# A change to a kernel

A Trainium2 kernel in Tile. Each change is traced through the code before it is run; then its result is given, and at the end why.

## The inputs

From the reference program:

~~~python
D_MODEL = 1024
BATCH = 1
SEQ = 256
DEPTH = 2
MEM_LEN = 256
EPS = 1e-6
NEG_INF = -1e30
FORCE_SCORE = 1e4
POOL_WIDTH = D_MODEL // 2
POOL_WINDOWS = (2, 4, 8, 16)
POOL_GROUPS = len(POOL_WINDOWS)
POOL_GROUP_DIM = POOL_WIDTH // POOL_GROUPS
DN_WIDTH = D_MODEL - POOL_WIDTH
DN_HEAD_DIM = 128
DN_HEADS = DN_WIDTH // DN_HEAD_DIM
DN_CONV = 4
DN_CHUNK = 64
A_SIZES = (POOL_WIDTH, DN_WIDTH, DN_WIDTH, DN_WIDTH, DN_WIDTH, DN_HEADS, DN_HEADS)
IN_A_COLS = POOL_WIDTH + 4 * DN_WIDTH + 2 * DN_HEADS
NSA_HEAD_DIM = 64
NSA_HEADS = D_MODEL // NSA_HEAD_DIM
NSA_GROUPS = 4
NSA_REP = NSA_HEADS // NSA_GROUPS
NSA_KV = NSA_GROUPS * NSA_HEAD_DIM
CMP_LEN = 32
CMP_STRIDE = 16
CMP_HIDDEN = 2 * NSA_HEAD_DIM
SLC_LEN = 64
SLC_TOP = 16
WINDOW = 512
NSA_QBLOCK = 32
C_SIZES = (D_MODEL, NSA_KV, NSA_KV, NSA_KV, NSA_KV, NSA_KV, NSA_KV, 3 * NSA_HEADS)
IN_C_COLS = D_MODEL + 6 * NSA_KV + 3 * NSA_HEADS
XA_HEADS = 4
XA_HEAD_DIM = D_MODEL // XA_HEADS
FF_DIM = 4 * D_MODEL
~~~

The reference program's inputs, by name, type and shape:

~~~text
x: float32 [1, 256, 1024]
mem: float32 [1, 256, 1024]
a_ln: float32 [1, 1024]
a_w_in: float32 [1, 1024, 2568]
a_pool_w: float32 [1, 4, 128, 128]
a_pool_scale: float32 [1, 512]
a_conv_w: float32 [1, 4, 1536]
a_a_log: float32 [1, 4]
a_dt_bias: float32 [1, 4]
a_o_norm: float32 [1, 128]
a_w_out: float32 [1, 1024, 1024]
c_ln: float32 [1, 1024]
c_w_in: float32 [1, 1024, 2608]
c_pe_k: float32 [1, 32, 64]
c_w1_k: float32 [1, 2048, 128]
c_w2_k: float32 [1, 128, 64]
c_pe_v: float32 [1, 32, 64]
c_w1_v: float32 [1, 2048, 128]
c_w2_v: float32 [1, 128, 64]
c_w_out: float32 [1, 1024, 1024]
xa_ln: float32 [2, 1024]
xa_mem_ln: float32 [2, 1024]
xa_wq: float32 [2, 1024, 1024]
xa_wk: float32 [2, 1024, 1024]
xa_wv: float32 [2, 1024, 1024]
xa_wo: float32 [2, 1024, 1024]
ff_ln: float32 [2, 1024]
ff_w1: float32 [2, 1024, 4096]
ff_w2: float32 [2, 4096, 1024]
final_ln: float32 [1024]
~~~

## The kernel

This version passes the check below. Parts that the changes do not touch are left out, as marked.

~~~python
import math
from contextlib import ExitStack, contextmanager
import numpy as np
import concourse.bass as bass
import concourse.tile as tile
from concourse import mybir
from concourse._compat import with_exitstack
F32 = mybir.dt.float32
F32R = mybir.dt.float32r
BF16 = mybir.dt.bfloat16
AF = mybir.ActivationFunctionType
ALU = mybir.AluOpType
AX = mybir.AxisListType
P = 128
D = 1024
KT = D // P
S = 256
NH = 4
EPS = 1e-6
NEG = -1e30
PAD = -3e38
SLOPES = [2.0 ** (-8.0 * (h + 1) / 16) for h in range(16)]
POOL_WIN = (2, 4, 8, 16)
MIX = """q0 cum kn0 kn1 kr e0 i0 e1 i1 g1 q1 inv1 v0 inv2 q2 v1 inv3 mem q3 v2 inv4 k0 v3 inv5 vn0 u0 u1 u2 pk u3 k1
k2 qn0 pw qn1 po0 inv6 po1 vn1 po2 k3 k4 k5 t1 k6 t2 po3 sh4 t3 k7 k8 t4 sh0""".split()
NSA = """sh2 kcvc w0 kskw pre0 vs gate kb0 kb1 q0 pre1 vw kb2 ck kb3 t0 t1 s0 w1 k0 q1 cv s1 v0 k1 s2 k2 v1 v2 s3 k3
t2 k4 s4 v3 s5 t3 v4 s6 v5 v6 s7 k5 k6 k7 v7 k8""".split()
XA = """sh2 v1 q0 q1 scale s0 q2 sh3 s1 p0 v2 s2 sh0 v3 p1 v4 o0 q3 p2 s3 o1 o2 p3 half o3""".split()
LARGE = 5
AHEAD = 150
WARM = 16
EVAC = 250
URGENT = 400
GAINS = ["a_ln", "xa_ln0", "ff_ln0", "c_ln", "xa_ln1", "ff_ln1", "xa_mem_ln0", "xa_mem_ln1"]
VEC = {}
_n = 0
for _name, _w in [(g, KT) for g in GAINS] + [
    ("pool_scale", 4), ("conv_w", 48), ("a_log", 4), ("dt_bias", 4), ("pe_k", 16), ("pe_v", 16),
    ("w2_k", P), ("w2_v", 64), ("o_norm", P),
]:
    VEC[_name] = (_n, _w)
    _n += _w
NVEC = _n
CST = {}
_n = 0
for _name, _w in [("ident", P), ("U", P), ("ident32", 32), ("masks", 5 * 32), ("inv", 64), ("anyok", 1)]:
    CST[_name] = (_n, _w)
    _n += _w
NCST = _n
# ... lines 50 to 56 left out
def trunk(ctx: ExitStack, tc: tile.TileContext, A, out, upto=99):
    nc = tc.nc
    pe, act, dve, pool = nc.tensor, nc.scalar, nc.vector, nc.gpsimd
    const = ctx.enter_context(tc.tile_pool(name="const", bufs=1))
    wraw = ctx.enter_context(tc.tile_pool(name="wraw", bufs=4))
    wspl = ctx.enter_context(tc.tile_pool(name="wspl", bufs=5))
    hpool = ctx.enter_context(tc.tile_pool(name="hpool", bufs=16))
    kvp = ctx.enter_context(tc.tile_pool(name="kvp", bufs=8))
    tiny = ctx.enter_context(tc.tile_pool(name="tiny", bufs=4))
    psA = ctx.enter_context(tc.tile_pool(name="psA", bufs=4, space=bass.MemoryType.PSUM))
    psB = ctx.enter_context(tc.tile_pool(name="psB", bufs=2, space=bass.MemoryType.PSUM))
    psT = ctx.enter_context(tc.tile_pool(name="psT", bufs=2, space=bass.MemoryType.PSUM))
    uid = [0]
    def nm(s):
        uid[0] += 1
        return f"{s}_{uid[0]}"
    def acc():
        return psA.tile([P, 512], F32, tag="acc", name=nm("acc"))
    def mb():
        return psB.tile([P, 512], F32, tag="mb", name=nm("mb"))
    def tp():
        return psT.tile([P, 512], F32, tag="tp", name=nm("tp"))
    phase = []
    def gt(tag, bufs, n=512, dt=F32):
        return phase[-1].tile([P, n], dt, tag=tag, name=nm(tag), bufs=bufs)
    @contextmanager
    def in_phase(name):
        with tc.tile_pool(name=name, bufs=1) as p:
            phase.append(p)
            yield
            phase.pop()
    def small(shape, tag, bufs=4):
        return tiny.tile(shape, F32, tag=tag, name=nm(tag), bufs=bufs)
    def f(ap):
        return ap.bitcast(F32)
    def b3(ap, n):
        return ap.rearrange("p (a b) -> p a b", b=n)
    xs = [[const.tile([P, 512], F32, name=f"x{t}{n}") for n in range(2)] for t in range(2)]
    cst = const.tile([P, NCST], F32, name="cst")
    vec = const.tile([P, NVEC], F32, name="vec")
    first = {}
    def early(name, i, n=1024, tag=None):
        if tag:
            t = wspl.tile([P, 1040], F32R, tag=tag, name=nm("early")).bitcast(F32)
        else:
            t = wraw.tile([P, 1040], F32, tag="raw", name=nm("raw"))
        nc.sync.dma_start(t[:, :n], A[name][i])
        first[name, i] = t
    early("xT", 0, 1028, "hi")
    early("a_ba", 0, 528)
    early("a_ba", 1, 528)
    early("xT", 1, 1028, "lo")
    early("a_ba", 2, 528)
    early("a_ba", 3, 528)
    early("a_k", 0, tag="hi")
    nc.sync.dma_start(cst[:, :P], A["cst"][:, :P])
    for t in range(2):
        nc.sync.dma_start(xs[t][0], A["x"][t, 0])
    for t in range(2):
        nc.sync.dma_start(xs[t][1], A["x"][t, 1])
    early("a_k", 1, tag="lo")
    nc.sync.dma_start(vec, A["vec"])
    nc.sync.dma_start(cst[:, P:], A["cst"][:, P:])
    memT = const.tile([P, KT, S], F32, name="memT")
    wz = memT[:, 0].bitcast(BF16)
    dve.memset(wz, 0.0)
    wp = mb()
    for _ in range(WARM):
        pe.matmul(wp, wz[:, :P], wz, start=True, stop=True)
    def C(name):
        o, w = CST[name]
        return cst[:, o:o + w]
    def V(name):
        o, w = VEC[name]
        return vec[:, o:o + w]
    ident = C("ident")
    U = C("U")
    mhalf = const.tile([P, 8], F32, name="mhalf")
    pool.memset(mhalf, -0.5)
    def wload(name, i, n=1024):
        if (name, i) in first:
            return first[name, i]
        raw = wraw.tile([P, 1040], F32, tag="raw", name=nm("raw"))
        nc.sync.dma_start(raw[:, :n], A[name][i])
        return raw
    share = [0, 0]
    def run(order, step):
        for s in order:
            if s.startswith("sh"):
                share[0] = int(s[2:])
            else:
                step[s]()
    def wsplit(name, i, n=1024):
        share[1] += 1
        lo_eng = pool if share[0] and share[1] % share[0] == 0 else dve
        raw = wload(name, i, n)
        hi = wspl.tile([P, 1040], F32R, tag="hi", name=nm("hi"))
        lo = wspl.tile([P, 1040], F32R, tag="lo", name=nm("lo"))
        with tc.high_priority(offset=AHEAD):
            act.activation(hi[:, :n], raw[:, :n], AF.Copy)
            lo_eng.tensor_sub(lo[:, :n], raw[:, :n], f(hi[:, :n]))
        return hi, lo
    def wunit(name, i, n=2048):
        for j in range(2):
            yield wsplit(name, 2 * i + j, n // 2)
    def mm3(ps, s, m, start, stop):
        (sh, sl), (mh, ml) = s, m
        pe.matmul(ps, sh, mh, start=start, stop=False)
        pe.matmul(ps, sh, ml, start=False, stop=False)
        pe.matmul(ps, sl, mh, start=False, stop=stop)
    def block_b(hT, name, i, evac, alloc=mb):
        hi, lo = wsplit(name, i)
        ps = alloc()
        h3, l3 = b3(hi[:, :1024], P), b3(lo[:, :1024], P)
        for k in range(KT):
            mm3(ps[:, :S], (h3[:, k], l3[:, k]), hT[k], k == 0, k == KT - 1)
        evac(i, ps[:, :S])
    def pair_b(hT, name, i, evac, alloc=mb):
        us = [wsplit(name, i + j) for j in range(2)]
        ps = [alloc() for _ in range(2)]
        for n in range(2):
            for (hi, lo), p in zip(us, ps):
                h3, l3 = b3(hi[:, :1024], P), b3(lo[:, :1024], P)
                for k in range(4 * n, 4 * n + 4):
                    mm3(p[:, :S], (h3[:, k], l3[:, k]), hT[k], k == 0, k == KT - 1)
        for j in range(2):
            evac(i + j, ps[j][:, :S])
    def dense_a(hT, name, c, ncols, evac, alloc, pieces=None, ready=None):
        pieces = pieces or [(0, ncols)]
        ps = [[alloc() for _ in pieces] for _ in range(2)]
        for kh in range(2):
            if ready:
                ready(kh)
            for j, (hi, lo) in enumerate(wunit(name, 2 * c + kh, 4 * ncols)):
                h3, l3 = b3(hi[:, :2 * ncols], ncols), b3(lo[:, :2 * ncols], ncols)
                for t in range(2):
                    for q, (o, w) in enumerate(pieces):
                        for k2 in range(2):
                            k = 4 * kh + 2 * j + k2
                            s = tuple(a[:, t * P:(t + 1) * P] for a in hT[k])
                            mm3(ps[t][q][:, :w], s, (h3[:, k2, o:o + w], l3[:, k2, o:o + w]), k == 0, k == KT - 1)
        for t in range(2):
            for q, (o, w) in enumerate(pieces):
                evac(t, q, ps[t][q][:, :w])
    def hpair():
        return (hpool.tile([P, S], F32R, tag="hh", name=nm("hh")), hpool.tile([P, S], F32R, tag="hl", name=nm("hl")))
    def evac_hl(src, dst, scale=1.0):
        hi, lo = dst
        act.activation(hi, src, AF.Copy, scale=scale)
        if isinstance(scale, float) and scale == 1.0:
            dve.tensor_sub(lo, src, f(hi))
        else:
            dve.scalar_tensor_tensor(lo, src, scale, f(hi), op0=ALU.mult, op1=ALU.subtract)
    def transposes(src, gain):
        def half(n):
            res = []
            for k0 in (4 * n, 4 * n + 2):
                ps = tp()
                for j in range(2):
                    for t in range(2):
                        pe.transpose(ps[:, j * S + t * P:j * S + (t + 1) * P], src(t, k0 + j), ident)
                for j in range(2):
                    d = hpair()
                    evac_hl(ps[:, j * S:(j + 1) * S], d, V(gain)[:, k0 + j:k0 + j + 1])
                    res.append(d)
            return res
        return half
    def x_block(t, k):
        return xs[t][k // 4][:, (k % 4) * P:(k % 4 + 1) * P]
    junk = const.tile([P, 512], BF16, name="junk")
    def sumsq(src, accum):
        act.activation(junk[:, :src.shape[-1]], src, AF.Square, accum_out=accum)
    def rsqrt_into(dst, src, eps, n):
        w = dst.shape[-1]
        dve.tensor_scalar(dst, src, 1.0 / n, eps, op0=ALU.mult, op1=ALU.add)
        pool.tensor_tensor(dst, dst, mhalf[:, :w], op=ALU.pow)
    def row_rstd(get):
        ss = small([P, 4], "ss")
        for t in range(2):
            for n in range(2):
                sumsq(get(t, n), ss[:, 2 * n + t:2 * n + t + 1])
        r = small([P, 2], "rstd")
        dve.tensor_add(r, ss[:, 0:2], ss[:, 2:4])
        rsqrt_into(r, r, EPS, D)
        return r
    def across(r, dst):
        ps = tp()
        for t in range(2):
            pe.matmul(ps[:, t * P:(t + 1) * P], r[:, t:t + 1].to_broadcast([P, P]), ident, start=True, stop=True)
        with tc.high_priority(offset=URGENT):
            act.activation(dst, ps[:, :S], AF.Copy)
        return dst
    def final_acc():
        return [[acc() for _ in range(2)] for _ in range(2)]
    def acc_unit(a, n, unit, yT, k0, first, last, ts=(0, 1)):
        hi, lo = unit
        h3, l3 = b3(hi[:, :1024], 512), b3(lo[:, :1024], 512)
        for t in ts:
            for k2 in range(2):
                k = k0 + k2
                s = tuple(z[:, t * P:(t + 1) * P] for z in yT[k])
                mm3(a[n][t], s, (h3[:, k2], l3[:, k2]), first and k2 == 0, last and k2 == 1)
    def x_add(a, n, scale=None):
        for t in range(2):
            if scale is None:
                dve.tensor_add(xs[t][n], a[n][t], xs[t][n])
            else:
                dve.scalar_tensor_tensor(xs[t][n], a[n][t], scale[:, t:t + 1], xs[t][n], op0=ALU.mult, op1=ALU.add)
    def mem_load():
        mm = [[kvp.tile([P, 528], F32, tag="vw", name=nm("mem"))[:, :512] for _ in range(2)] for _ in range(2)]
        for t in range(2):
            for n in range(2):
                nc.sync.dma_start(mm[t][n], A["mem"][t, n])
        for n in range(2):
            nc.sync.dma_start(memT[:, 4 * n:4 * n + 4], A["memT"][n])
        r = row_rstd(lambda t, n: mm[t][n])
        mb_ = across(r, kvp.tile([P, 528], F32, tag="vw", name=nm("mrb"))[:, :S])
        for k0 in range(0, KT, 2):
            dve.tensor_tensor(memT[:, k0:k0 + 2], memT[:, k0:k0 + 2], mb_.unsqueeze(1).to_broadcast([P, 2, S]), op=ALU.mult)
    def mem_hT(l):
        res = []
        for k in range(KT):
            d = hpair()
            evac_hl(memT[:, k], d, V(f"xa_mem_ln{l}")[:, k:k + 1])
            res.append(d)
        return res
    def kkw(dt=F32R):
        return kvp.tile([P, 512], dt, tag="kk", name=nm("kk"))
    def kvw():
        return kvp.tile([P, 528], F32R, tag="vw", name=nm("vw"))
    def mem_k(l, kT):
        mT = []
        def ev(i, ps):
            w = kkw()
            kT[i] = (w[:, :S], w[:, S:])
            with tc.high_priority(offset=EVAC):
                evac_hl(ps, kT[i])
        yield lambda: mT.extend(mem_hT(l))
        for i in range(8):
            yield lambda i=i: block_b(mT, f"xa_wk{l}", i, ev)
    def mem_v(l, v):
        mT = []
        yield lambda: mT.extend(mem_hT(l))
        def head(h):
            ps = [mb() for _ in range(2)]
            for j, (hi, lo) in enumerate(wunit(f"xa_wv{l}", h)):
                h3, l3 = b3(hi[:, :1024], S), b3(lo[:, :1024], S)
                for t in range(2):
                    for k2 in range(4):
                        k = 4 * j + k2
                        s = tuple(z[:, t * P:(t + 1) * P] for z in mT[k])
                        mm3(ps[t][:, :S], s, (h3[:, k2], l3[:, k2]), k == 0, k == KT - 1)
            for t in range(2):
                w = kvw()
                v[t, h] = (w[:, :S], w[:, S:2 * S])
                with tc.high_priority(offset=EVAC):
                    evac_hl(ps[t][:, :S], v[t, h])
        for h in range(4):
            yield lambda h=h: head(h)
    def mixer0():
        hT = []
        def tokens(n):
            xt = first["xT", n]
            for k in range(4):
                d = hpair()
                with tc.high_priority(offset=AHEAD):
                    evac_hl(xt[:, k * S:(k + 1) * S], d, xt[:, 1024 + k:1025 + k])
                hT.append(d)
        rr, s2, bn, mv = (small([P, w], f"n0_{i}", 1) for i, w in enumerate((2, 2, 12, 2)))
        rb = gt('rb', 1, S)
        def norm():
            for n in range(2):
                sumsq(xs[0][n], s2[:, n:n + 1])
                dve.bn_stats(bn[:, 6 * n:6 * n + 6], xs[1][n])
            dve.tensor_add(s2[:, 0:1], s2[:, 0:1], s2[:, 1:2])
            dve.tensor_scalar(rr[:, 0:1], s2[:, 0:1], 1.0 / D, EPS, op0=ALU.mult, op1=ALU.add)
            dve.bn_aggr(mv, bn)
            dve.scalar_tensor_tensor(mv[:, 1:2], mv[:, 0:1], mv[:, 0:1], mv[:, 1:2], op0=ALU.mult, op1=ALU.add)
            dve.tensor_scalar_add(rr[:, 1:2], mv[:, 1:2], EPS)
            pool.tensor_tensor(rr, rr, mhalf[:, :2], op=ALU.pow)
        conv = {}
        def conv_silu(which, h, ps):
            w = V("conv_w")[:, (which * 4 + h) * 4:(which * 4 + h) * 4 + 4]
            ct = gt('ct', 4)
            xp, c = ct[:, :S], ct[:, S:2 * S]
            with tc.high_priority(offset=EVAC):
                dve.tensor_tensor(xp, ps, rb, op=ALU.mult)
                act.activation(c, xp, AF.Copy, scale=w[:, 3:4])
            for j in (2, 1, 0):
                dve.scalar_tensor_tensor(c[:, 3 - j:], xp[:, :S - 3 + j], w[:, j:j + 1], c[:, 3 - j:], op0=ALU.mult, op1=ALU.add)
            th = xp
            act.activation(th, c, AF.Tanh, scale=0.5)
            key = (which, h // 2)
            if key not in conv:
                conv[key] = gt('cv', 6)
            dst = conv[key][:, (h % 2) * S:(h % 2 + 1) * S]
            dve.scalar_tensor_tensor(dst, th, 1.0, c, op0=ALU.add, op1=ALU.mult)
        def cT(which, h, t):
            o = (h % 2) * S + t * P
            return conv[(which, h // 2)][:, o:o + P]
        def hs(h):
            return slice(h * P, (h + 1) * P)
        onh = gt('onh', 1, P)
        GO = [gt('GO', 2) for _ in range(2)]
        ba = small([P, 2, 8], "ba", 1)
        def gate_half(t, ps, o):
            ct = gt('ct', 4)
            z, th = ct[:, :S], ct[:, S:]
            with tc.high_priority(offset=EVAC):
                act.activation(z, ps, AF.Copy, scale=rr[:, t:t + 1])
            act.activation(th, z, AF.Tanh, scale=0.5)
            dve.scalar_tensor_tensor(GO[t][:, o:o + S], th, 1.0, z, op0=ALU.add, op1=ALU.mult)
        def ev_ba(t, q, ps):
            with tc.high_priority(offset=EVAC):
                dve.tensor_scalar(ba[:, t], ps[:, 0:8], rr[:, t:t + 1], None, op0=ALU.mult)
            gate_half(t, ps[:, 8:264], 0)
        def ev_gate(t, q, ps):
            gate_half(t, ps, S)
            pool.tensor_tensor(b3(GO[t], P), b3(GO[t], P), onh.unsqueeze(1).to_broadcast([P, 4, P]), op=ALU.mult)
        held = []
        dense_a(hT, "a_ba", 0, 264, lambda *a: held.append(a), acc, ready=tokens)
        pair_b(hT, "a_k", 0, lambda i, ps: held.append((i, ps)), acc)
        with tc.high_priority(offset=URGENT):
            norm()
        across(rr, rb)
        for a in held:
            ev_ba(*a) if len(a) == 3 else conv_silu(1, *a)
        dve.tensor_scalar(onh, V("o_norm"), 0.5, None, op0=ALU.mult)
        sh = [P, 2, 4]
        beta, y, e, u1, ln, ld, ea = (small(sh if s != "ea" else [P, 4], s, 1) for s in ("beta", "y", "e", "u1", "ln", "ld", "ea"))
        act.activation(beta, ba[:, :, 0:4], AF.Exp, scale=-1.0)
        dve.tensor_tensor(y, ba[:, :, 4:8], V("dt_bias").unsqueeze(1).to_broadcast(sh), op=ALU.add)
        act.activation(e, y, AF.Abs)
        act.activation(e, e, AF.Exp, scale=-1.0)
        act.activation(ea, V("a_log"), AF.Exp)
        dve.tensor_scalar_add(u1, e, 1.0)
        act.activation(ln, u1, AF.Ln)
        dve.scalar_tensor_tensor(e, u1, -1.0, e, op0=ALU.add, op1=ALU.subtract)
        dve.reciprocal(u1, u1)
        dve.tensor_tensor(e, e, u1, op=ALU.mult)
        dve.tensor_tensor(ln, ln, e, op=ALU.subtract)
        dve.scalar_tensor_tensor(ln, y, 0.0, ln, op0=ALU.max, op1=ALU.add)
        dve.scalar_tensor_tensor(ld, ln, -1.0, ea.unsqueeze(1).to_broadcast(sh), op0=ALU.mult, op1=ALU.mult)
        dve.tensor_scalar_add(beta, beta, 1.0)
        dve.reciprocal(beta, beta)
        for i in (2, 3):
            block_b(hT, "a_k", i, lambda i, ps: conv_silu(1, i, ps))
        def blocks(name, ids, which):
            return [lambda i=i: block_b(hT, name, i, lambda i, ps: conv_silu(which, i, ps)) for i in ids]
        gc, egc, ela = (small(sh, s, 1) for s in ("gc", "egc", "ela"))
        ssk, ssq, rk2, rk, sA, sV, sK = (small(sh, s, 1) for s in ("ssk", "ssq", "rk2", "rk", "sA", "sV", "sK"))
        def cum():
            pg = tp()
            for t in range(2):
                pe.matmul(pg[:, 4 * t:4 * t + 4], U, ld[:, t], start=True, stop=True)
            dve.tensor_copy(gc, b3(pg[:, :8], 4))
            act.activation(egc, gc, AF.Exp)
        pk = []
        def k_nat(t):
            ps = tp()
            for h in range(4):
                pe.transpose(ps[:, hs(h)], cT(1, h, t), ident)
            for h in range(4):
                sumsq(ps[:, hs(h)], ssk[:, t, h:h + 1])
            kn = gt('pk', 2)
            dve.tensor_copy(kn, ps)
            pk.append(kn)
        def k_norm():
            dve.tensor_scalar_add(rk2, ssk, 4 * EPS)
            dve.reciprocal(sA, rk2)
            dve.tensor_tensor(sA, sA, beta, op=ALU.mult)
            pool.tensor_tensor(rk.rearrange("p a b -> p (a b)"), rk2.rearrange("p a b -> p (a b)"), mhalf, op=ALU.pow)
            dve.tensor_tensor(sK, sA, egc, op=ALU.mult)
            dve.scalar_tensor_tensor(sV, rk, 0.5, beta, op0=ALU.mult, op1=ALU.mult)
        E, AT, qe = [], [], []
        def e_mat(t):
            bc = acc()
            for h in range(4):
                pe.matmul(bc[:, hs(h)], ld[:, t, h:h + 1].to_broadcast([P, P]), U, start=True, stop=True)
            kk = acc()
            for h in range(4):
                pe.matmul(kk[:, hs(h)], cT(1, h, t), cT(1, h, t), start=True, stop=True)
# ... lines 439 to 449 left out
            else:
                qe.append(gt('qe', 1))
                act.activation(qe[0], bc, AF.Exp)
            E.append(am)
            AT.append(et)
        def pk_scale():
            for t, w in ((0, ela), (1, sK)):
                pool.tensor_tensor(b3(pk[t], P), b3(pk[t], P), w[:, t].unsqueeze(2).to_broadcast([P, 4, P]), op=ALU.mult)
        def heads(ps, lhs, rhs):
            for h in range(4):
                pe.matmul(ps[:, hs(h)], lhs[:, hs(h)], rhs[:, hs(h)], start=True, stop=True)
        T, B, Am = [], [], []
        def blocks32(ps, lhs, rhs):
            for q in range(4):
                for h in range(4):
                    o, c = slice(32 * q, 32 * q + 32), slice(32 * h, 32 * h + 32)
                    pe.matmul(ps[o, c], lhs[o, c], rhs[o, c], start=True, stop=True)
        def inv0(t):
# ... lines 468 to 478 left out
            T_ = gt('T', 2)
            dve.tensor_tensor(b3(T_[:, :P], 32), C("ident32").unsqueeze(1).to_broadcast([P, 4, 32]), a4[:, 0], op=ALU.subtract)
            B_ = gt('bc', 2, P)
            dve.transpose(B_, T_[:, :P])
            T.append(T_)
            B.append(B_)
            Am.append(am)
        def inv(l):
            ys = []
            for t in range(2):
                yp = acc()
                blocks32(yp, Am[t][:, l * P:(l + 1) * P], B[t])
                ys.append(gt('Y', 2))
                act.activation(ys[t][:, :P], yp[:, :P], AF.Copy)
            for t in range(2):
                dp = acc()
                blocks32(dp, T[t], ys[t])
                dve.tensor_tensor(B[t], B[t], dp[:, :P], op=ALU.subtract)
# ... lines 497 to 499 left out
        def expand():
            for t in range(2):
                Bf.append(gt('B', 2))
                pool.memset(Bf[t], 0.0)
                for q in range(4):
                    o = slice(32 * q, 32 * q + 32)
                    if t:
                        pool.tensor_copy(b3(Bf[t], P)[o, :, o], b3(B[t], 32)[o])
                    else:
                        act.activation(b3(Bf[t], P)[o, :, o], b3(B[t], 32)[o], AF.Copy)
        def inv_large(l):
# ... lines 511 to 517 left out
            for t in range(2):
                yp = acc()
                for o in os:
                    for h in range(4):
# ... lines 522 to 525 left out
                Y = gt('Y', 2)
                for o in os:
                    act.activation(Y[o:o + w, :n], yp[o:o + w, :n], AF.Copy)
                ys.append(Y)
            for t in range(2):
                dp = acc()
                for o in os:
                    for h in range(4):
# ... lines 534 to 544 left out
        yT = [None] * 8
        def pool_block(g, ps):
            win = POOL_WIN[g]
            ub, a, b = (pmt(g, i) for i in range(3))
            with tc.high_priority(offset=EVAC):
                dve.tensor_tensor(ub[:, :S], ps, rb, op=ALU.mult)
            act.activation(a[:, 16:], ub[:, :S], AF.Copy)
            pool.memset(a[:, :16], 0.0)
            pool.memset(b[:, :16], 0.0)
            sft = 1
            while sft < win:
                pool.tensor_tensor(b[:, 16:], a[:, 16:], a[:, 16 - sft:16 + S - sft], op=ALU.add)
                a, b = b, a
                sft *= 2
            c = b[:, 16:]
            pool.tensor_tensor(c[:, :16], a[:, 16:32], C("inv")[:, g * 16:(g + 1) * 16], op=ALU.mult)
            pool.tensor_tensor(c[:, :16], c[:, :16], ub[:, :16], op=ALU.subtract)
            dve.scalar_tensor_tensor(c[:, 16:], a[:, 32:], 1.0 / win, ub[:, 16:S], op0=ALU.mult, op1=ALU.subtract)
# ... lines 563 to 565 left out
        def pmt(g, i):
            if (g, i) not in pm_tiles:
                w = kvp.tile([P, 528], F32, tag="vw", name=nm("pm"))
                pm_tiles[g, i] = w[:, :272]
            return pm_tiles[g, i]
        pw_ = {}
        def pool_load():
            pw_[0] = kvp.tile([P, 528], F32, tag="vw", name=nm("pw"))
            nc.sync.dma_start(pw_[0][:, :512], A["pool_w"])
        def pool_out(g):
            po = mb()
            pe.matmul(po[:, :S], pw_[0][:, hs(g)], pool_c[g], start=True, stop=True)
            yT[g] = hpair()
            evac_hl(po[:, :S], yT[g], V("pool_scale")[:, g:g + 1])
        vn = []
        def v_nat(t):
            ps = tp()
            for h in range(4):
                pe.transpose(ps[:, hs(h)], cT(2, h, t), ident)
            v_ = gt('e', 2)
            dve.tensor_tensor(b3(v_, P), b3(ps, P), sV[:, t].unsqueeze(2).to_broadcast([P, 4, P]), op=ALU.mult)
            vn.append(v_)
        def q_nat(t):
            ps = tp()
            for h in range(4):
                pe.transpose(ps[:, hs(h)], cT(0, h, t), ident)
            for h in range(4):
                sumsq(ps[:, hs(h)], ssq[:, t, h:h + 1])
            kq = acc()
            for h in range(4):
                pe.matmul(kq[:, hs(h)], cT(1, h, t), cT(0, h, t), start=True, stop=True)
            dve.tensor_tensor(AT[t], kq, AT[t], op=ALU.mult)
            if t == 1:
                for h in range(0, 4, 2):
                    q2 = b3(conv[0, h // 2], S)[:, :, P:]
                    pool.tensor_tensor(b3(qe[0], P)[:, h:h + 2], q2, b3(qe[0], P)[:, h:h + 2], op=ALU.mult)
        qn2 = small(sh, "qn2", 1)
        def out_norm(t, po):
            ms = small([P, 4], "oms", 2)
            for h in range(4):
                sumsq(po[:, hs(h)], ms[:, h:h + 1])
            dve.scalar_tensor_tensor(ms, ms, 1.0 / 128, qn2[:, t], op0=ALU.mult, op1=ALU.add)
            pool.tensor_tensor(ms, ms, mhalf[:, :4], op=ALU.pow)
            yn = gt('Y', 2)
            for h in range(4):
                dve.scalar_tensor_tensor(yn[:, hs(h)], po[:, hs(h)], ms[:, h:h + 1], GO[t][:, hs(h)], op0=ALU.mult, op1=ALU.mult)
            return yn
        def out_t(t, yn):
            ps = tp()
            for h in range(4):
                pe.transpose(ps[:, hs(h)], yn[:, hs(h)], ident)
            for h in range(4):
                hi, lo = yT[4 + h]
                evac_hl(ps[:, hs(h)], (hi[:, t * P:(t + 1) * P], lo[:, t * P:(t + 1) * P]))
        late = {}
        def tail1():
            dve.tensor_scalar(qn2, ssq, EPS * 128.0, 4 * EPS * EPS * 128.0, op0=ALU.mult, op1=ALU.add)
            pu = acc()
            heads(pu, Bf[0], vn[0])
            late["v0"] = gt("al", 2, 5 * P)[:, :512]
            dve.tensor_copy(late["v0"], pu)
            pw = acc()
            heads(pw, pk[1], Bf[1])
            late["nw"] = gt("T", 2)
            act.activation(late["nw"], pw, AF.Copy, scale=-1.0)
        def tail2():
            pS = acc()
            heads(pS, pk[0], late["v0"])
            late["S1"] = gt("al", 2, 5 * P)[:, :512]
            act.activation(late["S1"], pS, AF.Copy)
            po = acc()
            heads(po, AT[0], late["v0"])
            late["y0"] = out_norm(0, po)
        def tail3():
            pv = acc()
            for h in range(4):
                pe.matmul(pv[:, hs(h)], Bf[1][:, hs(h)], vn[1][:, hs(h)], start=True, stop=False)
                pe.matmul(pv[:, hs(h)], late["nw"][:, hs(h)], late["S1"][:, hs(h)], start=False, stop=True)
            late["v1"] = gt("T", 2)
            dve.tensor_copy(late["v1"], pv)
        def tail4():
            for h in range(4):
                yT[4 + h] = hpair()
            out_t(0, late["y0"])
            po = acc()
            for h in range(4):
                pe.matmul(po[:, hs(h)], qe[0][:, hs(h)], late["S1"][:, hs(h)], start=True, stop=False)
                pe.matmul(po[:, hs(h)], AT[1][:, hs(h)], late["v1"][:, hs(h)], start=False, stop=True)
            late["y1"] = out_norm(1, po)
        K0 = {}
        step = {"cum": cum, "kr": k_norm, "pk": pk_scale, "mem": mem_load, "g1": lambda: dense_a(hT, "a_gate", 0, 256, ev_gate, acc), "pw": pool_load,
                "t1": tail1, "t2": tail2, "t3": tail3, "t4": tail4}
        for s, fs in (("q", blocks("a_q", range(4), 0)), ("v", blocks("a_v", range(4), 2)),
                      ("u", [lambda i=i: block_b(hT, "a_u", i, pool_block) for i in range(4)]),
                      ("po", [lambda g=g: pool_out(g) for g in range(4)]), ("k", mem_k(0, K0)),
                      ("inv", [lambda i=i: (inv if i < LARGE else inv_large)(i) for i in range(7)])):
            step.update((f"{s}{i}", f_) for i, f_ in enumerate(fs))
        for s, f_ in (("kn", k_nat), ("e", e_mat), ("i", inv0), ("qn", q_nat), ("vn", v_nat)):
            step.update((f"{s}{t}", lambda t=t, f_=f_: f_(t)) for t in range(2))
        run(MIX, step)
        last = lambda: out_t(1, late["y1"])
        return yT, K0, last
    def proj_half(a, name, yT, kh, last):
        for n in range(2):
            for j, u in enumerate(wunit(name, 2 * kh + n)):
                acc_unit(a, n, u, yT, 4 * kh + 2 * j, kh == 0 and j == 0, last and j == 1)
    def boundary(a, last_mm, gain, scale=None):
        hT = []
        half = transposes(x_block, gain) if gain else None
        for n in range(2):
            last_mm(n)
            with tc.high_priority(offset=URGENT):
                x_add(a, n, scale)
                if half:
                    hT += half(n)
        return hT
    def out_proj(name, yT, gain, mid=None):
        a = final_acc()
        proj_half(a, name, yT, 0, False)
        if mid:
            mid()
        def last(n):
            for j, u in enumerate(wunit(name, 2 + n)):
                acc_unit(a, n, u, yT, 4 + 2 * j, False, j == 1)
        return boundary(a, last, gain)
    def xattn(l, hT, K, Vm, bv, gain):
        sc = small([P, 2], "sc")
        def scale():
            r = row_rstd(lambda t, n: xs[t][n])
            dve.tensor_scalar(sc, r, 1.0 / 16, None, op0=ALU.mult)
        oT = [None] * 8
        qT = [None] * 8
        PT = [None] * 4
        def ev(i, ps):
            q = gt('q', 6, 512, F32R)
            qT[i] = (q[:, :S], q[:, S:])
            with tc.high_priority(offset=EVAC):
                evac_hl(ps, qT[i])
        def wq(h):
            for i in (2 * h, 2 * h + 1):
                block_b(hT, f"xa_wq{l}", i, ev)
        def scores(h):
            prs = []
            for t in range(2):
                ps = acc()
                for k in range(2):
                    s = tuple(z[:, t * P:(t + 1) * P] for z in qT[2 * h + k])
# ... lines 713 to 719 left out
                dve.tensor_scalar(pr, pr, rs, None, op0=ALU.mult)
                prs.append(pr)
            PT[h] = prs
        def probs_t(h):
            pt = tp()
            for t in range(2):
                for m in range(2):
                    pe.transpose(pt[:, m * S + t * P:m * S + (t + 1) * P], PT[h][t][:, m * P:(m + 1) * P], ident)
            PT[h] = (gt('PT', 6, 512, F32R), gt('PT', 6, 512, F32R))
            evac_hl(pt, PT[h])
        def out_(h):
            ph, pl = PT[h]
            for dv in range(2):
                ps = tp()
                for m in range(2):
                    s = tuple(z[:, dv * P:(dv + 1) * P] for z in Vm[m, h])
                    mm3(ps[:, :S], s, (ph[:, m * S:(m + 1) * S], pl[:, m * S:(m + 1) * S]), m == 0, m == 1)
                oT[2 * h + dv] = hpair()
                evac_hl(ps[:, :S], oT[2 * h + dv])
        a = []
        def first_half():
            a.extend(final_acc())
            proj_half(a, f"xa_wo{l}", oT, 0, False)
        step = {"scale": scale, "half": first_half}
        for s, f_ in (("q", wq), ("s", scores), ("p", probs_t), ("o", out_)):
            step.update((f"{s}{i}", lambda i=i, f_=f_: f_(i)) for i in range(4))
        step.update((f"v{i}", f_) for i, f_ in enumerate(bv))
        run(XA, step)
        def last(n):
            for j, u in enumerate(wunit(f"xa_wo{l}", 2 + n)):
                acc_unit(a, n, u, oT, 4 + 2 * j, False, j == 1)
        return boundary(a, last, gain)
    def mlp(l, hT, gain, end=False):
        r2 = small([P, 2], "r2")
        NG = 8
        ys = {}
        def up(g):
            ys[g] = []
            def ev(i, ps):
                rs = gt('rs', 6)
                rl, sq = rs[:, :S], rs[:, S:]
                hi, lo = hpair()
                with tc.high_priority(offset=EVAC):
                    act.activation(rl, ps, AF.Relu)
                    act.activation(hi, rl, AF.Square)
                pool.tensor_tensor(sq, rl, rl, op=ALU.mult)
                dve.tensor_sub(lo, sq, f(hi))
                ys[g].append((hi, lo))
            name = f"ff_w1{l}"
            pair_b(hT, name, 4 * g, ev)
            for i in (2, 3):
                block_b(hT, name, 4 * g + i, ev, tp)
        a = [None]
        def down(g, n):
            for j, u in enumerate(wunit(f"ff_w2{l}", 2 * g + n)):
                acc_unit(a[0], n, u, ys[g], 2 * j, g == 0 and j == 0, g == NG - 1 and j == 1)
        up(0)
        a[0] = final_acc()
        r = row_rstd(lambda t, n: xs[t][n])
        dve.tensor_tensor(r2, r, r, op=ALU.mult)
        fl = []
        for g in range(1, NG):
            if end and g == NG - 1:
                fl = [gt('fl', 2) for _ in range(2)]
                for n in range(2):
# ... lines 785 to 788 left out
        if end:
            return finish(a[0], [list(wunit(f"ff_w2{l}", 2 * (NG - 1) + n)) for n in range(2)], ys[NG - 1], r2, fl)
        return boundary(a[0], lambda n: down(NG - 1, n), gain, r2)
    def finish(a, us, yT, scale, fl):
        ss = small([P, 6], "fss", 1)
        rt = small([P, 4], "frt", 1)
        for t in range(2):
            pieces = [(0, 0, 512), (1, 0, 512)] if t == 0 else [(0, 0, 512), (1, 0, 256), (1, 256, 256)]
            prod = []
            for i, (n, o, w) in enumerate(pieces):
                c = slice(o, o + w)
                ps = mb()[:, c] if o else a[n][t][:, c]
                for j, (hi, lo) in enumerate(us[n]):
                    h3, l3 = b3(hi[:, :1024], 512), b3(lo[:, :1024], 512)
                    for k2 in range(2):
                        s = tuple(z[:, t * P:(t + 1) * P] for z in yT[2 * j + k2])
                        mm3(ps, s, (h3[:, k2, c], l3[:, k2, c]), o > 0 and j == 0 and k2 == 0, j == 1 and k2 == 1)
                x = xs[t][n][:, c]
                with tc.high_priority(offset=URGENT):
                    if w < 512 and o == 0:
                        x_ = xs[t][n]
                        dve.scalar_tensor_tensor(x_, a[n][t], scale[:, t:t + 1], x_, op0=ALU.mult, op1=ALU.add)
                    else:
                        dve.scalar_tensor_tensor(x, ps, scale[:, t:t + 1], x, op0=ALU.mult, op1=ALU.add)
                    sumsq(x, ss[:, 3 * t + i:3 * t + i + 1])
                if o == 0:
                    prod.append((gt('o', 4), n))
                dve.scalar_tensor_tensor(prod[-1][0][:, c], x, D ** 0.5, fl[n][:, c], op0=ALU.mult, op1=ALU.mult)
                if i == len(pieces) - 2:
                    dve.tensor_scalar(rt[:, t:t + 1], ss[:, 3 * t:3 * t + 1], D * EPS, None, op0=ALU.add)
                    if i:
# ... lines 820 to 832 left out
    def nsa(hT, gain, mid):
# ... lines 834 to 839 left out
        def proj2(name):
            def ev(t, q, ps):
                for i in range(2):
                    d = gt('z', 8)
                    src = b3(ps[:, i * 256:(i + 1) * 256], 64).unsqueeze(2).to_broadcast([P, 4, 2, 64])
                    act.activation(d.rearrange("p (g a d) -> p g a d", g=4, a=2), src, AF.Copy, scale=r[:, t:t + 1])
                    nat[name[2 * i:2 * i + 2], t] = d
            dense_a(hT, "c_" + name, 0, 512, ev, acc)
        KH = [kvw() for _ in range(4)]
        KL = [kvw() for _ in range(4)]
        CV = []
        def comp_pre(which):
            s = "kv"[which]
            Ev = gt('z', 8)
# ... lines 854 to 868 left out
        pre, w1 = {}, {}
        def w1_load(which):
            w1[which] = [kkw(F32) for _ in range(4)]
            for i in range(4):
                nc.sync.dma_start(w1[which][i], A["c_w1_" + "kv"[which]][i])
        def compress(which, Dk, w1, outs):
            ps = tp()
            for l2 in range(16):
                w3 = b3(w1[l2 // 4], P)
                pe.matmul(ps[:, :60], w3[:, l2 % 4], Dk[l2 // 8][:, l2 % 8], start=l2 == 0, stop=l2 == 15)
            th = gt('s60', 2, 64)[:, :60]
            act.activation(th, ps[:, :60], AF.Tanh, scale=0.5)
            for o in outs:
                dve.scalar_tensor_tensor(o, b3(th, 15), 1.0, b3(ps[:, :60], 15), op0=ALU.add, op1=ALU.mult)
        def comp_k():
            hp = gt('s60', 2, 64)
            pool.memset(hp, 0.0)
            compress(0, pre[0], w1[0], [b3(hp, 16)[:, :, :15]])
            ps = tp()
            pe.matmul(ps[:, :64], V("w2_k"), hp, start=True, stop=True)
            for g in range(4):
                evac_hl(ps[:, g * 16:(g + 1) * 16], (KH[g][:, 256:272], KL[g][:, 256:272]), 0.5)
# ... lines 891 to 904 left out
        def k_build(g):
            ps = tp()
            for i, nt in enumerate([("kw", 1), ("kw", 0), ("ks", 0), ("ks", 1)]):
                pe.transpose(ps[:, i * P:(i + 1) * P], nat[nt][:, g * P:(g + 1) * P], ident)
            for i in range(2):
                d = slice(272 * i, 272 * i + 256)
                evac_hl(ps[:, i * 256:(i + 1) * 256], (KH[g][:, d], KL[g][:, d]))
        gate = small([P, 2, 48], "gate", 1)
        vv = [gt('vv', 2) for _ in range(2)]
        def ev_vsgl(t, q, ps):
            act.activation(vv[t][:, :256], ps[:, :256], AF.Copy, scale=r[:, t:t + 1])
            dve.tensor_scalar(gate[:, t], ps[:, 256:304], r[:, t:t + 1], -1.0, op0=ALU.mult, op1=ALU.mult)
        def ev_vw(t, q, ps):
            act.activation(vv[t][:, 256:512], ps, AF.Copy, scale=r[:, t:t + 1])
        def gates():
            act.activation(gate, gate, AF.Exp)
            dve.tensor_scalar_add(gate, gate, 1.0)
            dve.reciprocal(gate, gate)
            dve.tensor_scalar(b3(gate[:, 0], 3)[:, :, 0], b3(gate[:, 0], 3)[:, :, 0], C("anyok"), None, op0=ALU.mult)
# ... lines 924 to 927 left out
        qn = {}
        def ev_q(c):
            def ev(t, q, ps):
                d = gt('qd', 3)
                dve.scalar_tensor_tensor(d, ps, r[:, t:t + 1], (qr0, qr1)[c], op0=ALU.mult, op1=ALU.mult)
                for i in range(2):
                    s = gt('qn', 4, 512, F32R)
                    s4 = s.rearrange("p (h a d) -> p h a d", h=4, a=2)
                    d3 = b3(d[:, i * 256:(i + 1) * 256], 64)
                    act.activation(s4[:, :, 0], d3, AF.Copy)
                    dve.tensor_sub(s4[:, :, 1], d3, f(s4[:, :, 0]))
                    qn[2 * c + i, t] = s
            return ev
        qs = {}
        ek = {}
        def q_t(g):
            for t in range(2):
                ps = tp()
                for h in range(4):
                    pe.transpose(ps[:, h * P:(h + 1) * P], f(qn[g, t][:, h * P:(h + 1) * P]), ident)
                qs[g, t] = gt('qs', 4, 512, F32R)
                act.activation(qs[g, t], ps, AF.Copy)
# ... lines 950 to 1033 left out
        step = {"kcvc": lambda: proj2("kcvc"), "kskw": lambda: proj2("kskw"), "gate": gates,
                "vs": lambda: dense_a(hT, "c_vsgl", 0, 304, ev_vsgl, acc),
                "vw": lambda: dense_a(hT, "c_vw", 0, 256, ev_vw, acc), "ck": comp_k, "cv": comp_v,
                "q0": lambda: dense_a(hT, "c_q", 0, 512, ev_q(0), acc), "q1": lambda: dense_a(hT, "c_q", 1, 512, ev_q(1), mb)}
        for s, f_, w in (("w", w1_load, 2), ("pre", comp_pre, 2), ("kb", k_build, 4), ("t", q_t, 4), ("s", scores, 8), ("v", values, 8)):
# ... lines 1039 to 1042 left out
    def mid():
        last()
        bv[0]()
# ... lines 1046 to 1049 left out
        hT = out_proj("a_w_out", yT, "xa_ln0" if upto > 1 else None, mid)
# ... lines 1051 to 1074 left out
    def tiles(x):
        return np.ascontiguousarray(x.reshape(2, P, 2, 512).transpose(0, 2, 1, 3))
    r["x"] = tiles(g["x"][0])
    r["mem"] = tiles(g["mem"][0])
    def halves(x):
        return x.T.reshape(2, 4, P, S).transpose(0, 2, 1, 3).reshape(2, P, 1024)
    r["xT"] = np.concatenate([halves(g["x"][0]), g["a_ln"][0].reshape(2, 4, P).transpose(0, 2, 1)], 2)
    r["memT"] = halves(g["mem"][0]).reshape(2, P, 4, S)
    def ua(w):
        n = w.shape[1]
        return w.reshape(-1, 2, P, n).transpose(0, 2, 1, 3).reshape(-1, P, 2 * n)
    def ub(w):
        n = w.shape[1]
        return w.reshape(KT, P, n // P, P).transpose(2, 1, 0, 3).reshape(-1, P, 1024)
    def uo(w):
        k = w.shape[0]
        return w.reshape(k // 512, 2, 2, P, 2, 512).transpose(0, 4, 1, 3, 2, 5).reshape(-1, P, 1024)
    def uv(w):
        return w.reshape(2, 4, P, 4, 256).transpose(3, 0, 2, 1, 4).reshape(-1, P, 1024)
# ... lines 1094 to 1116 left out
    def put(name, a):
        o, n = VEC[name]
        v[:, o:o + n] = a
    def part(x):
        return x.reshape(-1, P).T
# ... lines 1122 to 1139 left out
    def putc(name, a):
        o, n = CST[name]
        c[:, o:o + n] = a
# ... lines 1143 to 1153 left out
    def dist(t, keys):
        d = t * P + q - keys[None]
        return np.where(d >= 0, -d, NEG)
    def cmp(t):
        return np.concatenate([dist(t, np.arange(15) * 16 + 31), np.full((P, 1), PAD)], 1)
    lo, hi = np.arange(P), np.arange(P) + P
# ... lines 1160 to 1169 left out
def kernel(**inputs):
# ... lines 1171 to 1175 left out
    for name, a in packed.items():
        arrays[f"in_{name}_dram"] = a
        args[name] = nc.dram_tensor(f"in_{name}_dram", a.shape, F32, kind="ExternalInput").ap()
    o = nc.dram_tensor("out_0_dram", (2, 2, P, 512), F32, kind="ExternalOutput").ap()
# ... lines 1180 to 1185 left out
~~~

## The check

Each version is built for the chip and then run in the instruction-level simulator with its race detector on. The run must end, and the outputs must be finite and agree with the reference within bounds. A version can fail by a data race, a semaphore race, a deadlock, NaN or inf, wrong values, a read of memory that it has not written, or a refusal by the build. The simulator fills memory that was never written with NaN and refuses most reads of bytes that still belong to an earlier tile. Tile gives a tile its slot at its first write; tiles of one tag take their slots in the order in which the code first writes them, while other ready work may be reordered; a deadlock over slots is found when the kernel is built. The race detector takes semaphore waits and drains, with what follows from them, as order. Queue order serves between TensorE's matmuls and transposes, except in the row-tile case below; on another engine it does not order a compute instruction's write after an earlier compute instruction's read, whatever the distance. It also counts as data races, when nothing orders them, two engines on one PSUM bank and 32-partition quadrant, reads included; two matmuls from different row tiles of one tiling mode into one bank and quadrant; and two Pool instructions in which different Q7 cores both read or both write the same 16 partitions, the cores being counted from each operand's start partition. A wait on an engine's compute instruction covers its earlier compute instructions. Most reads of SBUF or PSUM bytes last written under another tensor's name are refused, padding included.

## Change 1, to the kernel above

~~~diff
--- before.py
+++ after.py
@@ -21,8 +21,9 @@
 PAD = -3e38
 SLOPES = [2.0 ** (-8.0 * (h + 1) / 16) for h in range(16)]
 POOL_WIN = (2, 4, 8, 16)
-MIX = """q0 cum kn0 kn1 kr e0 i0 e1 i1 g1 q1 inv1 v0 inv2 q2 v1 inv3 mem q3 v2 inv4 k0 v3 inv5 vn0 u0 u1 u2 pk u3 k1
-k2 qn0 pw qn1 po0 inv6 po1 vn1 po2 k3 k4 k5 t1 k6 t2 po3 sh4 t3 k7 k8 t4 sh0""".split()
+MIX = """f8 kn0 cum f2 kn1 f2 e0 kr f2 e1 f6 i0 i1 f5 inv1 f3 inv2 f3 inv3 f3 inv4 f3 inv5 f4 vn0 inv6 f4 vn1 t1 f3
+qn0 pk f2 t2 f3 t3 f3 qn1 t4 f99""".split()
+FILL = "g1 v0 mem v1 k0 v2 k1 v3 k2 q0 k3 q1 k4 q2 k5 q3 u0 u1 u2 pw u3 k6 po0 po1 k7 po2 po3 k8".split()
 NSA = """sh2 kcvc w0 kskw pre0 vs gate kb0 kb1 q0 pre1 vw kb2 ck kb3 t0 t1 s0 w1 k0 q1 cv s1 v0 k1 s2 k2 v1 v2 s3 k3
 t2 k4 s4 v3 s5 t3 v4 s6 v5 v6 s7 k5 k6 k7 v7 k8""".split()
 XA = """sh2 v1 q0 q1 scale s0 q2 sh3 s1 p0 v2 s2 sh0 v3 p1 v4 o0 q3 p2 s3 o1 o2 p3 half o3""".split()
@@ -164,12 +165,17 @@
         pe.matmul(ps, sh, mh, start=start, stop=False)
         pe.matmul(ps, sh, ml, start=False, stop=False)
         pe.matmul(ps, sl, mh, start=False, stop=stop)
-    def block_b(hT, name, i, evac, alloc=mb):
-        hi, lo = wsplit(name, i)
+    def block_b(hT, name, i, evac, alloc=mb, unit=None):
+        for _ in block_g(hT, name, i, evac, alloc, unit):
+            pass
+    def block_g(hT, name, i, evac, alloc=mb, unit=None):
+        hi, lo = unit or wsplit(name, i)
         ps = alloc()
         h3, l3 = b3(hi[:, :1024], P), b3(lo[:, :1024], P)
         for k in range(KT):
             mm3(ps[:, :S], (h3[:, k], l3[:, k]), hT[k], k == 0, k == KT - 1)
+            if k % 2 and k < KT - 1:
+                yield
         evac(i, ps[:, :S])
     def pair_b(hT, name, i, evac, alloc=mb):
         us = [wsplit(name, i + j) for j in range(2)]
@@ -181,7 +187,10 @@
                     mm3(p[:, :S], (h3[:, k], l3[:, k]), hT[k], k == 0, k == KT - 1)
         for j in range(2):
             evac(i + j, ps[j][:, :S])
-    def dense_a(hT, name, c, ncols, evac, alloc, pieces=None, ready=None):
+    def dense_a(*a, **k):
+        for _ in dense_g(*a, **k):
+            pass
+    def dense_g(hT, name, c, ncols, evac, alloc, pieces=None, ready=None):
         pieces = pieces or [(0, ncols)]
         ps = [[alloc() for _ in pieces] for _ in range(2)]
         for kh in range(2):
@@ -195,6 +204,7 @@
                             k = 4 * kh + 2 * j + k2
                             s = tuple(a[:, t * P:(t + 1) * P] for a in hT[k])
                             mm3(ps[t][q][:, :w], s, (h3[:, k2, o:o + w], l3[:, k2, o:o + w]), k == 0, k == KT - 1)
+                    yield
         for t in range(2):
             for q, (o, w) in enumerate(pieces):
                 evac(t, q, ps[t][q][:, :w])
@@ -293,7 +303,7 @@
                 evac_hl(ps, kT[i])
         yield lambda: mT.extend(mem_hT(l))
         for i in range(8):
-            yield lambda i=i: block_b(mT, f"xa_wk{l}", i, ev)
+            yield lambda i=i, f_=block_b: f_(mT, f"xa_wk{l}", i, ev)
     def mem_v(l, v):
         mT = []
         yield lambda: mT.extend(mem_hT(l))
@@ -371,17 +381,22 @@
                 dve.tensor_scalar(ba[:, t], ps[:, 0:8], rr[:, t:t + 1], None, op0=ALU.mult)
             gate_half(t, ps[:, 8:264], 0)
         def ev_gate(t, q, ps):
+            if t == 0:
+                dve.tensor_scalar(onh, V("o_norm"), 0.5, None, op0=ALU.mult)
             gate_half(t, ps, S)
             pool.tensor_tensor(b3(GO[t], P), b3(GO[t], P), onh.unsqueeze(1).to_broadcast([P, 4, P]), op=ALU.mult)
         held = []
-        dense_a(hT, "a_ba", 0, 264, lambda *a: held.append(a), acc, ready=tokens)
-        pair_b(hT, "a_k", 0, lambda i, ps: held.append((i, ps)), acc)
-        with tc.high_priority(offset=URGENT):
+        with tc.manual_schedule(engines={mybir.EngineType.Activation, mybir.EngineType.DVE}):
+            dense_a(hT, "a_ba", 0, 264, lambda *a: held.append(a), acc, ready=tokens)
+            us = [wsplit("a_k", 0)]
             norm()
-        across(rr, rb)
+            us.append(wsplit("a_k", 1))
+        for i in range(2):
+            block_b(hT, "a_k", i, lambda i, ps: held.append((i, ps)), acc, us[i])
+            if i == 0:
+                across(rr, rb)
         for a in held:
             ev_ba(*a) if len(a) == 3 else conv_silu(1, *a)
-        dve.tensor_scalar(onh, V("o_norm"), 0.5, None, op0=ALU.mult)
         sh = [P, 2, 4]
         beta, y, e, u1, ln, ld, ea = (small(sh if s != "ea" else [P, 4], s, 1) for s in ("beta", "y", "e", "u1", "ln", "ld", "ea"))
         act.activation(beta, ba[:, :, 0:4], AF.Exp, scale=-1.0)
@@ -402,7 +417,7 @@
         for i in (2, 3):
             block_b(hT, "a_k", i, lambda i, ps: conv_silu(1, i, ps))
         def blocks(name, ids, which):
-            return [lambda i=i: block_b(hT, name, i, lambda i, ps: conv_silu(which, i, ps)) for i in ids]
+            return [lambda i=i: block_g(hT, name, i, lambda i, ps: conv_silu(which, i, ps)) for i in ids]
         gc, egc, ela = (small(sh, s, 1) for s in ("gc", "egc", "ela"))
         ssk, ssq, rk2, rk, sA, sV, sK = (small(sh, s, 1) for s in ("ssk", "ssq", "rk2", "rk", "sA", "sV", "sK"))
         def cum():
@@ -653,16 +668,38 @@
                 pe.matmul(po[:, hs(h)], AT[1][:, hs(h)], late["v1"][:, hs(h)], start=False, stop=True)
             late["y1"] = out_norm(1, po)
         K0 = {}
-        step = {"cum": cum, "kr": k_norm, "pk": pk_scale, "mem": mem_load, "g1": lambda: dense_a(hT, "a_gate", 0, 256, ev_gate, acc), "pw": pool_load,
-                "t1": tail1, "t2": tail2, "t3": tail3, "t4": tail4}
-        for s, fs in (("q", blocks("a_q", range(4), 0)), ("v", blocks("a_v", range(4), 2)),
-                      ("u", [lambda i=i: block_b(hT, "a_u", i, pool_block) for i in range(4)]),
-                      ("po", [lambda g=g: pool_out(g) for g in range(4)]), ("k", mem_k(0, K0)),
-                      ("inv", [lambda i=i: (inv if i < LARGE else inv_large)(i) for i in range(7)])):
-            step.update((f"{s}{i}", f_) for i, f_ in enumerate(fs))
-        for s, f_ in (("kn", k_nat), ("e", e_mat), ("i", inv0), ("qn", q_nat), ("vn", v_nat)):
+        def filler():
+            def whole(f_):
+                f_()
+                return
+                yield
+            steps = {"g1": lambda: dense_g(hT, "a_gate", 0, 256, ev_gate, acc), "pw": lambda: whole(pool_load), "mem": lambda: whole(mem_load)}
+            for s, fs in (("q", blocks("a_q", range(4), 0)), ("v", blocks("a_v", range(4), 2)),
+                          ("u", [lambda i=i: block_g(hT, "a_u", i, pool_block) for i in range(4)]),
+                          ("po", [lambda g=g: whole(lambda: pool_out(g)) for g in range(4)]),
+                          ("k", [lambda f_=f_, i=i: f_(f_=block_g) if i else whole(f_) for i, f_ in enumerate(mem_k(0, K0))])):
+                steps.update((f"{s}{i}", f_) for i, f_ in enumerate(fs))
+            for s in FILL:
+                yield from steps[s]()
+                filled.add(s)
+                yield
+        filled = set()
+        rest = filler()
+        def after(s, f_):
+            while s not in filled:
+                next(rest)
+            f_()
+        step = {"cum": cum, "kr": k_norm, "pk": pk_scale, "t1": tail1, "t2": tail2, "t3": tail3, "t4": tail4}
+        step.update((f"inv{i}", lambda i=i: (inv if i < LARGE else inv_large)(i)) for i in range(7))
+        step.update((f"f{n}", lambda n=n: [next(rest, None) for _ in range(n)]) for n in range(100))
+        for s, f_ in (("kn", k_nat), ("e", e_mat), ("i", inv0)):
             step.update((f"{s}{t}", lambda t=t, f_=f_: f_(t)) for t in range(2))
-        run(MIX, step)
+        for s, f_, of in (("qn", q_nat, "q3"), ("vn", v_nat, "v3")):
+            step.update((f"{s}{t}", lambda t=t, f_=f_, of=of: after(of, lambda: f_(t))) for t in range(2))
+        with tc.manual_schedule(engines={mybir.EngineType.PE}):
+            run(MIX, step)
+            for _ in rest:
+                pass
         last = lambda: out_t(1, late["y1"])
         return yT, K0, last
     def proj_half(a, name, yT, kh, last):
~~~

### Trace

1. Hunks, in order.
 - `MIX` is rewritten with `fN` entries; `FILL` is new. This fixes the trace order of the mixer steps.
 - `block_b` becomes a wrapper over the generator `block_g`, which yields after k=1, 3, 5. It touches one `hi`/`lo` pair and one PSUM tile.
 - `dense_a` becomes a wrapper over `dense_g`, which yields after each `t` of each unit.
 - `mem_k` takes `f_=block_b` (`mb`, `kk`).
 - `ev_gate` now writes `onh`. The opening runs under `manual_schedule` on Activation and DVE, and `across` moves between the two `a_k` blocks (`acc`, `tp`, `hi`, `lo`).
 - `blocks` returns generators.
 - `step` is rebuilt with `filler`, `after` and `rest`, and PE runs under `manual_schedule`.

2. `block_g`: do the matmul groups stay whole? For k=0..7, `start` holds at k=0 and `stop` at k=7, with yields after 1, 3, 5. Other steps run between the parts, so another group could disturb the bank. The `mb` users in the mixer (`block_g`, `pool_out`) are all reached through the single generator `rest`, one after another, and inserted steps write `tp` or `acc` tiles. Two live PSUM tiles do not share a bank, so no foreign `start` clears the bits. The loop in `block_b` drains the generator, so `evac` still runs.

3. Opening, slots of `hi` (5). First writes: xT0, raw a_k0, ba0, ba1, ba2, then ba3, a_k0, a_k1. ba3 can take xT0's slot, which is free after `tokens(0)`; the next two need releases by the ba matmuls or the a_k0 split. Could manual ACT/DVE order block this? The matmuls on ba0 need only hT[0..1] and the split of ba0, both earlier. The `lo` tag has xT1 and raw a_k1 in front: ba3 lo follows `tokens(1)`, which frees xT1, and the a_k pair takes slots that the ba matmuls give back. No cycle.

4. `norm` and `across`: `rr` is written on DVE and then by Pool's pow before `across(rr, rb)` is traced; `rb` is written before `held` is evacuated by `conv_silu`. The four `acc` tiles (2 for a_ba, 2 for a_k) stay until then, and `across` uses `tp`, so it does not need one of them. `onh` is written at t=0 of `ev_gate`, before its first Pool read in the same call. `V("o_norm")` is loaded early. Closed.

5. Filler counts, in `next` calls. g1 takes 8 yields and one after `filled.add`, so 9; a block takes 3+1=4; `mem`, `k0`, `pw` and each `po` take 1. Cumulative ends: g1 9, v0 13, mem 14, v1 18, k0 19, v2 23, k1 27, v3 31, k2 35, q0 39, k3 43, q1 47, k4 51, q2 55, k5 59, q3 63, u0 67, u1 71, u2 75, pw 76, u3 80, k6 84, po0 85, po1 86, k7 90, po2 91, po3 92, k8 96. `MIX` spends 8, 10, 12, 14, 20, 25, 28, 31, 34, 37, 41 by the entry before vn0, and 45 by `vn1 t1`. So at vn0 v3 is done (31 < 41), while at t1 neither q2 nor q3 has been traced.

6. Does t1 need anything from the q path? Its first line is `dve.tensor_scalar(qn2, ssq, EPS * 128.0, ...)`, over all of `ssq` [P, 2, 4]. The only printed writer of `ssq` is in `q_nat`: `sumsq(ps[:, hs(h)], ssq[:, t, h:h + 1])`. Before the change, `qn0` and `qn1` stood ahead of `t1` in `MIX`. Now the order is `vn0 inv6 f4 vn1 t1 f3 qn0 pk f2 t2 f3 t3 f3 qn1 t4`. `qn0` runs after t1, and `qn1` later still. `filler` contains no `qn` step, and `after("q3", ...)` guards only the q blocks for q_nat itself.

7. Could scheduling rescue that read? Dependencies follow the traced accesses: at t1 no write of `ssq` has been traced, so the later `accum_out` writes are ordered after the read rather than before it. `manual_schedule` names only PE and does not move DVE's read behind them. `ssq` comes from `small(sh, s, 1)`, a tag of its own with one buffer, so no earlier tile under that tag wrote it. Nor does a hunk touch `tail1`: the hunk at 402 ends with offset +15 and the one at 653 begins with +15, with no edit between. The read of `ssq` therefore has no producer.

8. Where would the value go? `out_norm(0, po)` in `tail2` adds `qn2[:, t]` into `ms`, then Pool's pow and the product with `GO[t]` give `late["y0"]`, so an unwritten fill would reach the output if nothing stopped it earlier. How the builder treats a tile read before its first write, when the slot is only given at that write, the Trainium skill does not say; a refusal or a slot cycle is a lesser possibility.

9. Second ordering: `pk_scale` multiplies `pk[0]` by `ela` and `pk[1]` by `sK`, in place. `tail1` reads `pk[1]` through `heads(pw, pk[1], Bf[1])`. Before, `pk` preceded t1; now it follows qn0, after t1. So `late["nw"]` uses unscaled keys: finite but wrong for the second token tile. `pk[0]` is read in t2, after `pk`, and is right. The writer of `ela` falls among the omitted lines of `e_mat`.

10. Remaining places. `hpool`: 8 hT plus 8 mT fill 16. t4 comes at count 71, before u3 (80), so yT[4]'s pair waits for hT releases. Its evacuation is on ACT/DVE, which are not in manual order here; the fillers after it use `mb`, so PE can reach u3. `vw` (8): during u3 the needs are three kept `pool_c`, `pw` and three work tiles, 7, subject to the omitted `pool_block` lines. `kk` holds k1..k8 in 8. `f99` and the final loop drain `rest` before `yT` and `K0` are returned.

11. Weighing. Two faults are fixed by trace order on every schedule: `ssq` read in t1 before any write, and `pk[1]` read before its scaling. The first is met first, being t1's opening line and a read of bytes that nothing wrote; the wrong values would only show in a comparison at the end. The forecast is a failure as an unwritten read, with NaN, a build refusal or a slot deadlock as other faces of the same read.

Verdict before the run: it reads memory that it has not written, or goes out of bounds (chance of passing: 3 in 100).

### Result

The version read memory that it had not written, or went out of bounds.

~~~text
RuntimeError: Attempt to read data for sbuf tensor ssq_79_450 (id: 85) accessed memory that's uninitialized
~~~

## Trying a fix

Steps 6 and 7 found this: `ssq_79_450` is the `ssq` that `tail1` reads before `q_nat` writes it. The repair computes each `qn2[:, t]` inside `q_nat`, keeping late q fillers. Step 9's slip, `pk` after `t1`, is mended by moving `pk` ahead.

~~~diff
--- before.py
+++ after.py
@@ -22,6 +22,6 @@
 SLOPES = [2.0 ** (-8.0 * (h + 1) / 16) for h in range(16)]
 POOL_WIN = (2, 4, 8, 16)
-MIX = """f8 kn0 cum f2 kn1 f2 e0 kr f2 e1 f6 i0 i1 f5 inv1 f3 inv2 f3 inv3 f3 inv4 f3 inv5 f4 vn0 inv6 f4 vn1 t1 f3
-qn0 pk f2 t2 f3 t3 f3 qn1 t4 f99""".split()
+MIX = """f8 kn0 cum f2 kn1 f2 e0 kr f2 e1 f6 i0 i1 f5 inv1 f3 inv2 f3 inv3 f3 inv4 f3 inv5 f4 vn0 inv6 f4 vn1 pk t1 f3
+qn0 f2 t2 f3 t3 f3 qn1 t4 f99""".split()
 FILL = "g1 v0 mem v1 k0 v2 k1 v3 k2 q0 k3 q1 k4 q2 k5 q3 u0 u1 u2 pw u3 k6 po0 po1 k7 po2 po3 k8".split()
 NSA = """sh2 kcvc w0 kskw pre0 vs gate kb0 kb1 q0 pre1 vw kb2 ck kb3 t0 t1 s0 w1 k0 q1 cv s1 v0 k1 s2 k2 v1 v2 s3 k3
@@ -607,4 +607,5 @@
             for h in range(4):
                 sumsq(ps[:, hs(h)], ssq[:, t, h:h + 1])
+            dve.tensor_scalar(qn2[:, t], ssq[:, t], EPS * 128.0, 4 * EPS * EPS * 128.0, op0=ALU.mult, op1=ALU.add)
             kq = acc()
             for h in range(4):
@@ -635,5 +636,4 @@
         late = {}
         def tail1():
-            dve.tensor_scalar(qn2, ssq, EPS * 128.0, 4 * EPS * EPS * 128.0, op0=ALU.mult, op1=ALU.add)
             pu = acc()
             heads(pu, Bf[0], vn[0])
~~~

Each half of `qn2` now follows the four sums it reads; `qn0` precedes `t2` and `qn1` precedes `t4`, where the halves are used. `pk` precedes both readers of the scaled keys. No tile or buffer is added. The remaining risk is a fault after `t1` that the first one hid, such as `t4` at filler count 71 before `u3`, or something in the left-out lines. The build already passed slot allocation, so a pass is likely. Chance of passing: 83 in 100.

The patched version read memory that it had not written, or went out of bounds.

~~~text
RuntimeError: Attempt to read data for sbuf tensor sA_82_453 (id: 88) accessed memory that's uninitialized
~~~

### A second try, on top of the first

The `ssq` fault no longer shows; another that it hid now does. `sA_82_453` is the tile `sA`, whose only printed writers stand in `k_norm`, step `kr`. No printed line outside `k_norm` reads it, so the reader likely stands in the left-out lines of `e_mat`. Before the change `MIX` had `kn0 kn1 kr e0 i0 e1 i1`; the change wrote `kn1 f2 e0 kr f2 e1`, so `e0` is traced before `kr` and its read gets no producer. `inv0` is also partly left out, but `i0` and `i1` follow `kr` in both orders and cannot be the reader. The repair must trace `kr` before `e0`. Its own inputs are ready there: both halves of `ssk` from `kn0` and `kn1`, `egc` from `cum`, and `beta`. The filler counts stay as they are.

~~~diff
--- before.py
+++ after.py
@@ -22,5 +22,5 @@
 SLOPES = [2.0 ** (-8.0 * (h + 1) / 16) for h in range(16)]
 POOL_WIN = (2, 4, 8, 16)
-MIX = """f8 kn0 cum f2 kn1 f2 e0 kr f2 e1 f6 i0 i1 f5 inv1 f3 inv2 f3 inv3 f3 inv4 f3 inv5 f4 vn0 inv6 f4 vn1 pk t1 f3
+MIX = """f8 kn0 cum f2 kn1 f2 kr e0 f2 e1 f6 i0 i1 f5 inv1 f3 inv2 f3 inv3 f3 inv4 f3 inv5 f4 vn0 inv6 f4 vn1 pk t1 f3
 qn0 f2 t2 f3 t3 f3 qn1 t4 f99""".split()
 FILL = "g1 v0 mem v1 k0 v2 k1 v3 k2 q0 k3 q1 k4 q2 k5 q3 u0 u1 u2 pw u3 k6 po0 po1 k7 po2 po3 k8".split()
~~~

With `kr` ahead of `e0`, every later reader of `sA`, `sV` and `sK` finds them written, as in the passing kernel. `k_norm` takes no PSUM and no slot of a shared tag, so the move adds no wait over slots. What remains is `e1` standing before `i0`, which rests on left-out lines, and the late `t4`. Both survived the build twice, but values and races were not compared, so some doubt stays. Chance of passing: 84 in 100.

The patched version passed the check.

The run confirms the orders `kr` before `e0` and `pk` before `t1`, and the `qn2` halves computed in `q_nat`, as a set; it was not run on a chip. No run tested the `pk` move alone. The second try guessed that `e_mat` reads `sA`; its diff only moves `kr` ahead of `e0`, so the pass places the read in step `e0`, though the reading line itself is left out. The patch cures the faults, keeps `FILL`, the generators and both `manual_schedule` blocks, and gives up `e0` ahead of `kr`.

## Why change 1 failed

The rule that decides both faults is the check's: most reads of bytes that nothing has written are refused, these two among them. Tile orders accesses as the code traces them, so a read traced before its only writer gets no producer, and the later write is placed behind it. `small(..., 1)` gives such a statistics tile a tag and a buffer of its own, so nothing older fills it.

Before the change, the order of `MIX` alone protected these lines: `qn0` and `qn1` stood ahead of `t1`, and `kr` ahead of `e0`. The trace missed the second pair. Its reader of `sA` stands in left-out lines of `e_mat`, as the second diff and its pass imply; the printed code gives only the writer and the order.

A chip would be harmed too (not run): `qn2` would be computed from whatever lay in the bytes of `ssq` and enter `ms` in `out_norm`, scaling the delta-net outputs.

The trace in hindsight. Steps 5 to 7 decided the first fault, and the recounts hold: 45 filler calls are spent by t1, v3 ends at 31, q3 at 63, and t4 comes at 71.

Step 2 is false in "all reached through the single generator `rest`": the `block_b` calls for `a_k` 2 and 3 also use `mb`, drained before `run`. Its conclusion about whole groups stands.

The result settles step 8's doubt: the program was built, and the simulator refused the read. Step 11's "Two faults" is one short: the second run showed a third reordering, `e0` ahead of `kr`, which no step looked at. Step 9's fault follows from the code but was masked; the patched version lacks it, since `pk` precedes `t1`. Step 10's late `t4` stays at count 71 in the patched version and passed. Its `vw` count leaned on the omitted lines of `pool_block`.

To carry over. When a step list that fixes trace order is rewritten, list for each moved step every tile that it reads, small statistics tiles and tiles scaled in place included, and find each writer that it needs earlier in the new list. Compare every pair of steps whose order flipped, since one unwritten read can hide the next. A guard on one step's inputs, such as `after("q3", ...)`, does not order that step before its own consumers.
